# Adaptive-norm transformer layer with top-k and stick-breaking attention and squared-ReLU feed-forward

A Trainium2 kernel in Tile, and a series of changes to it. Each change is traced through the code, then its result is given.

The kernel computes one transformer layer over 512 tokens (four tiles of 128) and 1024 channels; `ada_dot` forms the modulation columns on VectorE from the broadcast `csilu` rows in `cb[0]`. Weights pass through three `st` tiles, are split into a high and a low part in four `whi` and four `wlo` slots, and are multiplied in three passes by `mm3` into PSUM banks of the tags `mm`, `s`, `o` and `tr`. In the attention phase `main_stream` writes the projections, and after each of its yields `tick()` advances the indexer, the `attend` tasks and their units; flags in `tens` order these tasks, and `manual_schedule` fixes the order of PE. Then a merge loop gates both branches, the `w_out` product and `residual` update `x1`, and `w_ff1`, a squared ReLU and `w_ff2` finish the layer. Tile orders the rest by the reads and writes of each tile, and the space of a closed pool passes to a later pool when its tiles are released after their last accessor.

## The inputs

The reference program's inputs, by name, type and shape:

~~~text
x: float32 [1, 512, 1024]
c: float32 [1, 1024]
w_ada: float32 [1, 1024, 6144]
b_ada: float32 [1, 6144]
g_pre_mix: float32 [1, 1024]
w_in: float32 [1, 1024, 5704]
w_up_a: float32 [1, 512, 1024]
w_up_b: float32 [1, 512, 1024]
w_out: float32 [1, 1024, 1024]
g_post_mix: float32 [1, 1024]
g_pre_ffn: float32 [1, 1024]
w_ff1: float32 [1, 1024, 4096]
w_ff2: float32 [1, 4096, 1024]
g_post_ffn: float32 [1, 1024]
~~~

## The kernel

This version passes the check below.

~~~python
from contextlib import ExitStack
import concourse.bass as bass
import concourse.tile as tile
from concourse import mybir
from concourse.masks import make_identity
F32 = mybir.dt.float32
F32R = mybir.dt.float32r
BF16 = mybir.dt.bfloat16
AF = mybir.ActivationFunctionType
ALU = mybir.AluOpType
AX = mybir.AxisListType
P = 128
D = 1024
L = 512
NT = L // P
KT = D // P
HD = 64
NH = 8
FF = 4096
MF = FF // P
TOPK = 128
EPS = 1e-6
VA1 = 512 - HD - NH
VREST = (512 - VA1 + 512) // 2
V_CUTS = ((0, 3), (3, 6), (6, 8))
IDX_SCALE = (HD ** -0.5) * (NH ** -0.5)
QK_SCALE = HD ** -0.5
FILL = -3.0e38
SENT = -3.4e38
OFF = -1.0e30
ISC0 = (0, 0, 256, 640)
MSK0 = (0, 128, 384, 768)
PT_STRIDE = 384
PT_WORDS = 3 * PT_STRIDE + L
WBUF = 4
LAST = 4
EARLY = 4
EVAC = 3
ORDER = "bbggbggbaagggg"
AHEAD = 2
ROWS = 6
IDX_GAP = 1
TOP_GAP = (1, 1, 1)
LAG_A, LAG_B, V_LAG = 3, 4, 2
GAP_A = (1, 2, 2, 2)
GAP_B = (1, 2, 2, 2)
MANUAL = {mybir.EngineType.PE}
BANKS = {"mm": 2, "s": 3, "o": 1, "tr": 2}
WARM = (0, 0, 12, 50)
def layer_kernel(tc, x, ada, vecs, rope, w_first, w_v, w_b, w_a, w_gate, w_up, w_out, w_ff1, w_ff2, out):
    nc = tc.nc
    es = ExitStack()
    with es:
        per = es.enter_context(tc.tile_pool(name="per", bufs=1))
        psum = es.enter_context(tc.tile_pool(name="psum", bufs=2, space=bass.MemoryType.PSUM))
        cnt = [0]
        def uid(name):
            cnt[0] += 1
            return f"{name}_{cnt[0]}"
        csilu = per.tile([P, KT], F32, name="csilu")
        vec = per.tile([P, 88], F32, name="vec")
        nc.sync.dma_start(vec, vecs)
        ropet = per.tile([P, NT, 16], F32, name="ropet")
        nc.scalar.dma_start(ropet, rope)
        identr = per.tile([P, P], F32R, name="identr")
        identb = per.tile([P, P], BF16, name="identb")
        with tc.tile_pool(name="eye", bufs=1) as eye:
            ident0 = eye.tile([P, P], F32, name="ident0")
            make_identity(nc, ident0)
            nc.vector.tensor_copy(identr, ident0)
            nc.vector.tensor_copy(identb, ident0)
        ident = identr.bitcast(F32)
        strict = per.tile([P, P], BF16, name="strict")
        nc.gpsimd.memset(strict, 0.0)
        nc.gpsimd.affine_select(out=strict, in_=strict, pattern=[[-1, P]], compare_op=ALU.is_gt,
                                fill=OFF, base=0, channel_multiplier=1)
        zero = per.tile([P, 1], F32, name="zero")
        nc.gpsimd.memset(zero, 0.0)
        eps = per.tile([P, 1], F32, name="eps")
        nc.gpsimd.memset(eps, EPS)
        mod = per.tile([P, 48], F32, name="mod")
        g1 = per.tile([P, KT], F32, name="g1")
        g2 = per.tile([P, KT], F32, name="g2")
        ga = per.tile([P, 2 * KT], F32, name="ga")
        def stage(src, w=D):
            st = per.tile([P, D], F32, name=uid("st"), tag="st", bufs=3)
            nc.sync.dma_start(st[:, :w], src)
            return st
        def split(dst_hi, dst_lo, src):
            nc.scalar.activation(dst_hi, src, AF.Copy)
            nc.vector.tensor_tensor(dst_lo, src, dst_hi.bitcast(F32), op=ALU.subtract)
        wmore = []
        turn, wturn = [0], [0]
        def wload(src, w=D):
            st = stage(src, w)
            pool, tag, nb = per, "", WBUF
            if wmore:
                wturn[0] = (wturn[0] + 1) % (WBUF + 1)
                if wturn[0] == 0:
                    pool, tag, nb = wmore[0], "x", 1
            hi = pool.tile([P, D], F32R, name=uid("whi"), tag="whi" + tag, bufs=nb)
            lo = pool.tile([P, D], F32R, name=uid("wlo"), tag="wlo" + tag, bufs=nb)
            split(hi[:, :w], lo[:, :w], st[:, :w])
            return hi, lo
        def scaled_gain(dst, j, g0):
            nc.vector.scalar_tensor_tensor(dst, mod[:, j:j + 1], 1.0, vec[:, g0:g0 + 1], op0=ALU.add, op1=ALU.mult)
        def gated_gain(i, j, g0):
            nc.vector.tensor_tensor(ga[:, i:i + 1], mod[:, j:j + 1], vec[:, g0:g0 + 1], op=ALU.mult)
        def bank(tag, dt=F32):
            return psum.tile([P, 512], dt, name=uid(tag), tag=tag, bufs=BANKS[tag])
        def mm(o, lhsT, rhs, start, stop):
            nc.tensor.matmul(o, lhsT, rhs, start=start, stop=stop)
        def mm3(o, s_hi, s_lo, m_hi, m_lo, first, last):
            mm(o, s_hi, m_hi, first, False)
            mm(o, s_hi, m_lo, False, False)
            mm(o, s_lo, m_hi, False, last)
        cb = []
        def rows_of(dst, cols, copy):
            for i in range(2):
                ps = bank("tr")
                for j in range(4):
                    k = 4 * i + j
                    nc.tensor.transpose(ps[:, j * P:(j + 1) * P], cols[:, k:k + 1].to_broadcast([P, P]), ident)
                copy(dst[:, i * 512:(i + 1) * 512], ps)
        def small(w=1):
            return per.tile([P, w], F32, name=uid("sm"), tag=f"small{w}", bufs=12 if w == 1 else 4)
        def rstd_of(parts):
            r = parts[0]
            if len(parts) == 2:
                r = small()
                nc.vector.tensor_tensor(r, parts[0], parts[1], op=ALU.add)
            nc.scalar.activation(r, r, AF.Sqrt, scale=1.0 / D, bias=eps)
            nc.vector.reciprocal(r, r)
            return r
        flip = [0]
        def evac(dst, src):
            flip[0] += 1
            if flip[0] % EVAC:
                nc.scalar.activation(dst, src, AF.Copy)
            else:
                nc.vector.tensor_copy(dst, src)
        h_es = ExitStack()
        hpool = h_es.enter_context(tc.tile_pool(name="hT", bufs=1))
        hTh = [hpool.tile([P, L], F32R, name=f"hTh{k}") for k in range(KT)]
        hTl = [hpool.tile([P, L], F32R, name=f"hTl{k}") for k in range(KT)]
        u_es = ExitStack()
        up = u_es.enter_context(tc.tile_pool(name="u8", bufs=1))
        def slot(name, dt=F32, a=4):
            t = up.tile([P, 2048], dt, name=uid(name), tag="u8", bufs=6)
            return t.rearrange("p (a b) -> p a b", a=a)
        def half_slot(name, dt=F32):
            return up.tile([P, 1024], dt, name=uid(name), tag="u4", bufs=4)
        s_es = ExitStack()
        sp = s_es.enter_context(tc.tile_pool(name="start", bufs=1, side="right"))
        def first_ada(j):
            st = sp.tile([P, D], F32, name=uid("sa"), tag="sa", bufs=6)
            nc.sync.dma_start(st, ada[j])
            return st
        def ada_dot(j, st):
            nc.vector.tensor_tensor_reduce(out=st, in0=st, in1=cb[0], scale=1.0, scalar=vec[:, j:j + 1],
                                           op0=ALU.mult, op1=ALU.add, accum_out=mod[:, j:j + 1])
        def ada_cols(j):
            ada_dot(j, stage(ada[j]))
        xs = [slot(f"xs{i}", a=2) for i in range(2)]
        xv = x.rearrange("(t p) d -> t p d", p=P)
        for t in range(NT):
            nc.sync.dma_start(xs[t // 2][:, t % 2, :], xv[t])
        m_es = ExitStack()
        m_es.enter_context(tc.manual_schedule(engines={mybir.EngineType.DVE, mybir.EngineType.Activation, mybir.EngineType.PE}))
        ccol = vec[:, 80:88]
        nc.scalar.activation(csilu, ccol, AF.Sigmoid)
        nc.vector.tensor_tensor(csilu, csilu, ccol, op=ALU.mult)
        warm = small()
        nc.scalar.activation(warm, csilu[:, 0:1], AF.Sqrt, scale=0.0, bias=eps)
        cb.append(sp.tile([P, D], F32, name="cb"))
        rows_of(cb[0], csilu, nc.vector.tensor_copy)
        junk = sp.tile([P, D], BF16, name="junk")
        for t in range(NT):
            xt = xs[t // 2][:, t % 2, :]
            ss = small()
            nc.scalar.activation(junk, xt, AF.Square, accum_out=ss)
            r = rstd_of([ss])
            nc.vector.tensor_scalar(xt, xt, r, None, op0=ALU.mult)
        qi = slot("qi")
        acc_q = [None, bank("mm"), bank("mm"), bank("s")]
        acc_k = [bank("s"), bank("s"), bank("o"), bank("tr")]
        wfirst = {}
        def prepare(k):
            sc, sh = first_ada(8 + k), first_ada(k)
            st = stage(w_first[k])
            ada_dot(8 + k, sc)
            ada_dot(k, sh)
            scaled_gain(g1[:, k:k + 1], 8 + k, 48 + k)
            pt = bank("tr")
            for t in range(NT):
                nc.tensor.transpose(pt[:, t * P:(t + 1) * P], xs[t // 2][:, t % 2, k * P:(k + 1) * P], ident)
                for _ in range(WARM[t] if k == 0 else 0):
                    mm(acc_k[3][:, :P], identb, identb, True, True)
            hi = per.tile([P, D], F32R, name=uid("whi"), tag="whi", bufs=WBUF)
            lo = per.tile([P, D], F32R, name=uid("wlo"), tag="wlo", bufs=WBUF)
            split(hi, lo, st)
            hf = sp.tile([P, L], F32, name=uid("hf"), tag="hf", bufs=2)
            nc.scalar.activation(hf, pt, AF.Identity, scale=g1[:, k:k + 1], bias=mod[:, k:k + 1])
            split(hTh[k], hTl[k], hf)
            wfirst[k] = hi, lo
        prepare(0)
        for k in range(KT):
            if k + 1 < KT:
                prepare(k + 1)
            hi, lo = wfirst[k]
            for acc, cs in ((acc_q, slice(0, 512)), (acc_k, slice(512, D))):
                for t in range(NT):
                    if acc[t] is not None:
                        ts = slice(t * P, (t + 1) * P)
                        mm3(acc[t], hTh[k][:, ts], hTl[k][:, ts], hi[:, cs], lo[:, cs], k == 0, k == KT - 1)
        m_es.close()
        isc = slot("isc", a=1)[:, 0]
        kw = isc[:, 1152:1152 + NT * (HD + NH)].rearrange("p (t d) -> p t d", t=NT)
        for t in range(1, NT):
            nc.scalar.activation(qi[:, t - 1], acc_q[t], AF.Copy)
        va = slot("va")
        def first_out(t, ps):
            nc.vector.tensor_copy(kw[:, t, :HD], ps[:, :HD])
            nc.vector.tensor_scalar(kw[:, t, HD:], ps[:, HD:HD + NH], IDX_SCALE, None, op0=ALU.mult)
            nc.scalar.activation(va[:, t, :VA1], ps[:, HD + NH:], AF.Copy)
        for t in range(NT):
            first_out(t, acc_k[t])
        s_es.close()
        t_es = ExitStack()
        tp = t_es.enter_context(tc.tile_pool(name="tmp", bufs=1, side="right"))
        def row(name, dt=F32):
            return tp.tile([P, 512], dt, name=uid(name), tag="row", bufs=ROWS)
        def pt_tile(e):
            return tp.tile([P, PT_WORDS], F32, name=uid("pT"), tag=f"pT{e}")
        def do_rope(v, nh, t0=0):
            nt = NT - t0
            co = ropet[:, t0:, None, 0:8].to_broadcast([P, nt, nh, 8])
            si = ropet[:, t0:, None, 8:16].to_broadcast([P, nt, nh, 8])
            n = nt * nh * 8
            v1, v2 = v[:, :, :, 0:8], v[:, :, :, 8:16]
            ra, rb = row("ra"), row("rb")
            a, b, d, e = (r[:, i * 256:i * 256 + n].rearrange("p (t h d) -> p t h d", t=nt, h=nh)
                          for r in (ra, rb) for i in range(2))
            nc.vector.tensor_tensor(a, v1, co, op=ALU.mult)
            nc.vector.tensor_tensor(b, v2, si, op=ALU.mult)
            nc.vector.tensor_tensor(d, v2, co, op=ALU.mult)
            nc.vector.tensor_tensor(e, v1, si, op=ALU.mult)
            nc.vector.tensor_tensor(v1, a, b, op=ALU.subtract)
            nc.vector.tensor_tensor(v2, d, e, op=ALU.add)
        def q_parts(src):
            s = tp.tile([P, NT, 2, HD], F32R, name=uid("qs"), tag="qs")
            nt = src.shape[1]
            split(s[:, NT - nt:, 0, :], s[:, NT - nt:, 1, :], src)
            return s
        def k_parts(src):
            s = tp.tile([P, NT, 3, HD], F32R, name=uid("ks"), tag="ks")
            split(s[:, :, 0, :], s[:, :, 1, :], src)
            nc.scalar.activation(s[:, :, 2, :], s[:, :, 0, :].bitcast(F32), AF.Copy)
            return s
        def q_pair():
            return tp.tile([P, 2, L], F32R, name=uid("qT"), tag="qT", bufs=2)
        def k_pair():
            return tp.tile([P, 4, L], F32R, name=uid("kT"), tag="kT", bufs=2)
        def turned(dst, s, i, t0=0):
            ps = bank("tr", F32R)
            for t in range(t0, NT):
                nc.tensor.transpose(ps[:, t * P:(t + 1) * P], s[:, t, i:i + 2].rearrange("p a d -> p (a d)"), identr)
            evac(dst[:, t0 * P:], ps[:, t0 * P:].bitcast(F32))
        def scores(q, kk, b, more=False):
            n = max(256, (b + 1) * P)
            ps = bank("s")
            mm(ps[:, :n], q[:, b * P:(b + 1) * P], kk[:, 0, :n], True, False)
            mm(ps[:, :n], q[:, b * P:(b + 1) * P], kk[:, 1, :n], False, not more)
            return ps
        mask = tp.tile([P, 1280], BF16, name="mask")
        nc.gpsimd.memset(mask[:, :P], 0.0)
        nc.gpsimd.affine_select(out=mask[:, :P], in_=mask[:, :P], pattern=[[-1, P]], compare_op=ALU.is_ge,
                                fill=OFF, base=0, channel_multiplier=1)
        tasks = []
        now = [0]
        tens = {}
        def spawn(gen, delay=0):
            tasks.append([now[0] + delay, gen])
        def tick():
            now[0] += 1
            for task in list(tasks):
                if task[0] <= now[0]:
                    try:
                        task[0] = now[0] + next(task[1])
                    except StopIteration:
                        tasks.remove(task)
        def indexer():
            do_rope(kw[:, :, None, :HD], 1)
            s = k_parts(kw[:, :, :HD])
            do_rope(qi[:, :NT - 1].rearrange("p t (h d) -> p t h d", h=NH), NH, 1)
            yield 2
            kk = tp.tile([P, 2, L], F32R, name="kTi")
            for i in range(2):
                turned(kk[:, i], s, i)
            head = lambda h: q_parts(qi[:, :NT - 1, h * HD:(h + 1) * HD])
            s = head(0)
            yield 2
            prev = None
            for h in range(NH + 1):
                q = None
                if h < NH:
                    q = tp.tile([P, L], F32R, name=uid("qTi"), tag="qTi", bufs=2)
                    turned(q, s, 0, 1)
                    if h + 1 < NH:
                        s = head(h + 1)
                    yield 1
                if prev is not None:
                    for b in range(1, NT):
                        n = (b + 1) * P
                        ps = scores(prev, kk, b)
                        r = row("rel")
                        nc.scalar.activation(r[:, :n], ps[:, :n], AF.Relu)
                        dst = isc[:, ISC0[b]:ISC0[b] + n]
                        w = kw[:, b, HD + h - 1:HD + h]
                        if h == 1:
                            nc.vector.tensor_scalar(dst, r[:, :n], w, None, op0=ALU.mult)
                        else:
                            nc.vector.scalar_tensor_tensor(dst, r[:, :n], w, dst, op0=ALU.mult, op1=ALU.add)
                    yield IDX_GAP
                prev = q
            for b in range(1, NT):
                dg = isc[:, ISC0[b] + b * P:ISC0[b] + (b + 1) * P]
                nc.gpsimd.affine_select(out=dg, in_=dg, pattern=[[-1, P]], compare_op=ALU.is_ge,
                                        fill=FILL, base=0, channel_multiplier=1)
            for i in range(TOPK // 8):
                for b in range(1, NT):
                    cur = isc[:, ISC0[b]:ISC0[b] + (b + 1) * P]
                    m8 = small(8)
                    nc.vector.max(out=m8, in_=cur)
                    nc.vector.match_replace(out=cur, in_to_replace=m8, in_values=cur, imm_value=SENT)
                    yield TOP_GAP[b - 1]
            for b in range(1, NT):
                n = (b + 1) * P
                nc.vector.tensor_scalar(mask[:, MSK0[b]:MSK0[b] + n], isc[:, ISC0[b]:ISC0[b] + n],
                                        -3.3e38, OFF, op0=ALU.is_gt, op1=ALU.mult)
            tens["mask"] = True
        def unit(hp, b, qk, v_src, rows, pT, lag, close):
            n = (b + 1) * P
            ps = [rows(qk[e][0], qk[e][1], b) for e in range(2)]
            yield lag
            while hp and f"v{rows.__name__}{hp - 1}" not in tens:
                yield 1
            for e in range(2):
                tr = bank("tr")
                for j in range(b + 1):
                    nc.tensor.transpose(tr[:, j * P:(j + 1) * P], ps[e][:, j * P:(j + 1) * P], ident)
                src = tr[:, :n].rearrange("p (j q) -> p j q", q=P)
                if b * P + (b + 1) * PT_STRIDE <= PT_WORDS:
                    dst = pT[e][:, b * P:b * P + (b + 1) * PT_STRIDE].rearrange("p (j q) -> p j q", q=PT_STRIDE)
                    evac(dst[:, :, :P], src)
                else:
                    dst = pT[e][:, b * P:b * P + b * PT_STRIDE].rearrange("p (j q) -> p j q", q=PT_STRIDE)
                    evac(dst[:, :, :P], src[:, :b])
                    evac(pT[e][:, b * P + b * PT_STRIDE:b * P + b * PT_STRIDE + P], src[:, b])
            if b < NT - 1:
                return
            yield V_LAG
            o = bank("o")
            for j in range(NT):
                for e in range(2):
                    h = 2 * hp + e
                    mm(o[e * HD:(e + 1) * HD, j * P:], v_src[:, j, h * HD:(h + 1) * HD],
                       pT[e][:, j * PT_STRIDE + j * P:j * PT_STRIDE + L], j == 0, j == NT - 1)
            close(hp, o)
            tens[f"v{rows.__name__}{hp}"] = True
        def attend(key, v_src, rows, lag, gap, close):
            for hp in range(NH // 2):
                while f"{key}{hp}" not in tens:
                    yield 1
                pT = [pt_tile(e) for e in range(2)]
                for b in range(NT):
                    spawn(unit(hp, b, tens[f"{key}{hp}"], v_src, rows, pT, lag, close))
                    yield gap[b]
        def rows_a(q, kk, b):
            n = (b + 1) * P
            ps = scores(q, kk, b)
            nm, sm = small(), small()
            p = row("p")
            nc.vector.tensor_tensor_reduce(out=p[:, :n], in0=ps[:, :n], in1=mask[:, MSK0[b]:MSK0[b] + n], scale=-1.0,
                                           scalar=3.0e38, op0=ALU.add, op1=ALU.min, accum_out=nm)
            nc.scalar.activation(p[:, :n], p[:, :n], AF.Exp, scale=-1.0, bias=nm, accum_out=sm)
            nc.vector.reciprocal(sm, sm)
            nc.vector.tensor_scalar(p[:, :n], p[:, :n], sm, None, op0=ALU.mult)
            return p
        def rows_b(q, kk, b):
            n = (b + 1) * P
            ps = scores(q, kk, b, True)
            mm(ps[:, b * P:n], identb, strict, False, True)
            a, be = row("a"), row("be")
            nc.scalar.activation(a[:, :n], ps[:, :n], AF.Sigmoid, scale=-1.0)
            nc.scalar.activation(be[:, :n], ps[:, :n], AF.Sigmoid)
            nc.vector.tensor_tensor_scan(a[:, n - 1::-1], a[:, n - 1::-1], zero.to_broadcast([P, n]), 1.0,
                                         op0=ALU.mult, op1=ALU.add)
            nc.vector.tensor_tensor(be[:, :n - 1], be[:, :n - 1], a[:, 1:n], op=ALU.mult)
            return be
        srcs = [(w_v[g, i, :, :(k1 - k0) * VREST], (k1 - k0) * VREST) for g in range(2) for i, (k0, k1) in enumerate(V_CUTS)]
        feeds = {"b": iter(w_b[i] for i in range(8)), "g": iter(w_gate[i] for i in range(8)), "a": iter(w_a[i] for i in range(8))}
        for kind in ORDER:
            srcs += [(next(feeds[kind]), D) for _ in range({"b": 2, "g": 1, "a": 4}[kind])]
        ready = []
        def wnext(i=[0]):
            while len(ready) < min(len(srcs), i[0] + 1 + AHEAD):
                ready.append(wload(*srcs[len(ready)]))
            i[0] += 1
            return ready[i[0] - 1]
        def cols_T(w):
            hi, lo = w
            ps = bank("mm")
            for k in range(KT):
                cs = slice(k * P, (k + 1) * P)
                mm3(ps, hi[:, cs], lo[:, cs], hTh[k], hTl[k], k == 0, k == KT - 1)
                if k % 2 and k < KT - 1:
                    yield
            return ps
        def pair_b(hp):
            qq = q_pair()
            kk = k_pair()
            ps = yield from cols_T(wnext())
            for e in range(2):
                r, o = slice(e * HD, (e + 1) * HD), slice((1 - e) * HD, (2 - e) * HD)
                nc.scalar.activation(qq[r, e], ps[r], AF.Copy, scale=QK_SCALE)
                nc.vector.scalar_tensor_tensor(qq[o, e], ps[r], QK_SCALE, qq[r, e].bitcast(F32), op0=ALU.mult, op1=ALU.subtract)
            yield
            ps = yield from cols_T(wnext())
            for e in range(2):
                r, o = slice(e * HD, (e + 1) * HD), slice((1 - e) * HD, (2 - e) * HD)
                nc.scalar.activation(kk[r, 2 * e], ps[r], AF.Copy)
                nc.scalar.activation(kk[o, 2 * e + 1], ps[r], AF.Copy)
                nc.vector.tensor_tensor(kk[r, 2 * e + 1], ps[r], kk[r, 2 * e].bitcast(F32), op=ALU.subtract)
                evac(kk[o, 2 * e], kk[r, 2 * e + 1].bitcast(F32))
            yield
            tens[f"b{hp}"] = [(qq[:, e], kk[:, 2 * e:2 * e + 2]) for e in range(2)]
        def project(dst, scale):
            ws = [wnext(), wnext()]
            for t in range(NT):
                ts = slice(t * P, (t + 1) * P)
                ps = bank("mm")
                for k in range(KT):
                    hi, lo = ws[k // 4]
                    cs = slice((k % 4) * 256, (k % 4 + 1) * 256)
                    mm3(ps[:, :256], hTh[k][:, ts], hTl[k][:, ts], hi[:, cs], lo[:, cs], k == 0, k == KT - 1)
                    if k == 3:
                        yield
                nc.scalar.activation(dst[:, t], ps[:, :256], AF.Copy, scale=scale)
                if t == NT - 1:
                    do_rope(dst.rearrange("p t (h d) -> p t h d", h=4), 4)
                yield
        def project_v(g, outs):
            ws = [wnext() for _ in V_CUTS]
            for t in range(NT):
                ts = slice(t * P, (t + 1) * P)
                ps = bank("mm")
                for i, (k0, k1) in enumerate(V_CUTS):
                    hi, lo = ws[i]
                    for k in range(k0, k1):
                        cs = slice((k - k0) * VREST, (k - k0 + 1) * VREST)
                        mm3(ps[:, :VREST], hTh[k][:, ts], hTl[k][:, ts], hi[:, cs], lo[:, cs], k == 0, k == KT - 1)
                        if k == 3:
                            yield
                for dst, d0, s0, w in outs:
                    nc.scalar.activation(dst[:, t, d0:d0 + w], ps[:, s0:s0 + w], AF.Copy)
                yield
        def prep_a(g):
            qa, ka = tens[f"p{g}"]
            for hp in (2 * g, 2 * g + 1):
                while hp > 1 and f"vrows_a{hp - 2}" not in tens:
                    yield 1
                q, kk = q_pair(), k_pair()
                for e in range(2):
                    cs = slice((hp % 2) * P + e * HD, (hp % 2) * P + (e + 1) * HD)
                    qs, ks = q_parts(qa[:, :, cs]), k_parts(ka[:, :, cs])
                    yield 2
                    turned(q[:, e], qs, 0)
                    for i in range(2):
                        turned(kk[:, 2 * e + i], ks, i)
                    yield 1
                while "mask" not in tens or "vrows_b3" not in tens:
                    yield 1
                tens[f"a{hp}"] = [(q[:, e], kk[:, 2 * e:2 * e + 2]) for e in range(2)]
        def main_stream():
            vb = tens["vb"]
            r = 512 - VA1
            yield from project_v(0, ((va, VA1, 0, r), (vb, 0, r, VREST - r)))
            yield from project_v(1, ((vb, VREST - r, 0, VREST),))
            nb = ng = na = 0
            for kind in ORDER:
                if kind == "b":
                    yield from pair_b(nb)
                    nb += 1
                elif kind == "g":
                    ps = yield from cols_T(wnext())
                    nc.scalar.activation(tens["sga"][ng // 4][:, ng % 4], ps, AF.Copy)
                    ng += 1
                    yield
                else:
                    qa = half_slot("qa").rearrange("p (t d) -> p t d", t=NT)
                    ka = half_slot("ka").rearrange("p (t d) -> p t d", t=NT)
                    yield from project(qa, QK_SCALE)
                    yield from project(ka, 1.0)
                    tens[f"p{na}"] = (qa, ka)
                    spawn(prep_a(na))
                    na += 1
        def close_b(hp, o):
            if "ob" not in tens:
                tens["ob"] = slot("ob")
            nc.scalar.activation(tens["ob"][:, hp], o, AF.Copy)
        def close_a(hp, o):
            if "oah" not in tens:
                tens["oah"], tens["oal"] = slot("oah", F32R), slot("oal", F32R)
            split(tens["oah"][:, hp], tens["oal"][:, hp], o)
        tens["vb"] = slot("vb")
        tens["sga"] = [slot("sga") for _ in range(2)]
        order_es = ExitStack()
        order_es.enter_context(tc.manual_schedule(engines=MANUAL))
        spawn(indexer())
        spawn(attend("b", tens["vb"], rows_b, LAG_B, GAP_B, close_b))
        spawn(attend("a", va, rows_a, LAG_A, GAP_A, close_a))
        for _ in main_stream():
            tick()
        while tasks:
            tick()
        order_es.close()
        t_es.close()
        m_es = ExitStack()
        mp = m_es.enter_context(tc.tile_pool(name="merged", bufs=1, side="right"))
        mgh = [mp.tile([P, L], F32R, name=f"mgh{m}") for m in range(KT)]
        mgl = [mp.tile([P, L], F32R, name=f"mgl{m}") for m in range(KT)]
        obh = [half_slot("obh", F32R).rearrange("p (a b) -> p a b", a=2) for _ in range(2)]
        obl = [half_slot("obl", F32R).rearrange("p (a b) -> p a b", a=2) for _ in range(2)]
        obh, obl = ([t[:, i] for t in o for i in range(2)] for o in (obh, obl))
        for i in range(4):
            split(obh[i], obl[i], tens["ob"][:, i])
        oah, oal = ([tens[n][:, i] for i in range(4)] for n in ("oah", "oal"))
        cb[0] = mp.tile([P, D], F32, name="cb2")
        rows_of(cb[0], csilu, evac)
        def drain(gen):
            while True:
                try:
                    next(gen)
                except StopIteration as e:
                    return e.value
        gsl = slot("mrg")
        for m in range(KT):
            pg = drain(cols_T(wload(w_gate[KT + m])))
            sgb, ta = gsl[:, 2 * (m % 2)], gsl[:, 2 * (m % 2) + 1]
            nc.scalar.activation(sgb, pg, AF.Sigmoid)
            hi, lo = wload(w_up[m])
            pa, pb = bank("s"), bank("s")
            for ps, oh, ol, c0 in ((pb, obh, obl, 512), (pa, oah, oal, 0)):
                for k in range(4):
                    cs = slice(c0 + k * P, c0 + (k + 1) * P)
                    mm3(ps, hi[:, cs], lo[:, cs], oh[k], ol[k], k == 0, k == 3)
            nc.vector.tensor_tensor(sgb, pb, sgb, op=ALU.mult)
            sga = tens["sga"][m // 4][:, m % 4]
            nc.scalar.activation(sga, sga, AF.Sigmoid)
            nc.vector.tensor_tensor(ta, pa, tens["sga"][m // 4][:, m % 4], op=ALU.mult)
            nc.vector.tensor_tensor(sgb, sgb, ta, op=ALU.add)
            split(mgh[m], mgl[m], sgb)
            ada_cols(32 + m)
            scaled_gain(g2[:, m:m + 1], 32 + m, 64 + m)
            ada_cols(24 + m)
            ada_cols(16 + m)
            gated_gain(m, 16 + m, 56 + m)
            ada_cols(40 + m)
            gated_gain(KT + m, 40 + m, 72 + m)
        u_es.close()
        h_es.close()
        def residual(pool, ys, xt, gb, done_half):
            jk = pool.tile([P, 512], BF16, name=uid("jk"), tag="jk")
            yg = pool.tile([P, D], F32, name=uid("yg"), tag="yg", bufs=2)
            parts = []
            for n in range(2):
                cs = slice(n * 512, (n + 1) * 512)
                ss = small()
                nc.scalar.activation(jk, ys[n], AF.Square, accum_out=ss)
                nc.vector.tensor_tensor(yg[:, cs], ys[n], gb[:, cs], op=ALU.mult)
                parts.append(ss)
            r = rstd_of(parts)
            for n in range(2):
                cs = slice(n * 512, (n + 1) * 512)
                nc.vector.scalar_tensor_tensor(xt[:, cs], yg[:, cs], r, xt[:, cs], op0=ALU.mult, op1=ALU.add)
                done_half(n, cs)
        x1p = es.enter_context(tc.tile_pool(name="x1p", bufs=1))
        x1 = [x1p.tile([P, D], F32, name=f"x1_{t}") for t in range(NT)]
        for t in range(NT):
            nc.gpsimd.dma_start(x1[t], xv[t])
        wmore.append(x1p)
        h2_es = ExitStack()
        h2p = h2_es.enter_context(tc.tile_pool(name="h2p", bufs=1))
        h2h = h2p.tile([P, KT, L], F32R, name="h2h")
        h2l = h2p.tile([P, KT, L], F32R, name="h2l")
        w_es = ExitStack()
        wp = w_es.enter_context(tc.tile_pool(name="wres", bufs=1))
        ga1b = wp.tile([P, D], F32, name="ga1b")
        rows_of(ga1b, ga[:, :KT], evac)
        wo = []
        for k in range(KT):
            if k < WBUF:
                wo.append(wload(w_out[k]))
            else:
                st = stage(w_out[k])
                hi = wp.tile([P, D], F32R, name=f"woh{k}")
                lo = wp.tile([P, D], F32R, name=f"wol{k}")
                split(hi, lo, st)
                wo.append((hi, lo))
        for t in range(NT):
            ts = slice(t * P, (t + 1) * P)
            tag = ("mm", "s")[t % 2]
            ys = [bank(tag), bank(tag)]
            for n in range(2):
                cs = slice(n * 512, (n + 1) * 512)
                for k in range(KT):
                    hi, lo = wo[k]
                    mm3(ys[n], mgh[k][:, ts], mgl[k][:, ts], hi[:, cs], lo[:, cs], k == 0, k == KT - 1)
            sq = []
            def half_sq(n, cs):
                jk = wp.tile([P, 512], BF16, name=uid("jk"), tag="jk")
                ss = small()
                nc.scalar.activation(jk, x1[t][:, cs], AF.Square, accum_out=ss)
                sq.append(ss)
            residual(wp, ys, x1[t], ga1b, half_sq)
            r = rstd_of(sq)
            xn = wp.tile([P, D], F32, name=uid("xn"), tag="yg", bufs=2)
            for n in range(2):
                nc.vector.tensor_scalar(xn[:, n * 512:(n + 1) * 512], x1[t][:, n * 512:(n + 1) * 512], r, None, op0=ALU.mult)
                pt = bank("tr")
                for i in range(4):
                    k = 4 * n + i
                    nc.tensor.transpose(pt[:, i * P:(i + 1) * P], xn[:, k * P:(k + 1) * P], ident)
                hf = wp.tile([P, 4, P], F32, name=uid("h2f"), tag="h2f", bufs=2)
                ks = slice(4 * n, 4 * n + 4)
                nc.vector.tensor_tensor(hf, pt.rearrange("p (a b) -> p a b", a=4),
                                        g2[:, ks].unsqueeze(2).to_broadcast([P, 4, P]), op=ALU.mult)
                nc.vector.tensor_tensor(hf, hf, mod[:, 24 + 4 * n:28 + 4 * n].unsqueeze(2).to_broadcast([P, 4, P]), op=ALU.add)
                split(h2h[:, ks, ts], h2l[:, ks, ts], hf)
        w_es.close()
        m_es.close()
        u2p = es.enter_context(tc.tile_pool(name="u2p", bufs=1, side="right"))
        u2 = [u2p.tile([P, L], F32, name=f"u2_{m}") for m in range(MF)]
        f2p = es.enter_context(tc.tile_pool(name="f2p", bufs=1, side="right"))
        ga2b = f2p.tile([P, D], F32, name="ga2b")
        def ff1(m, w, t0, t1):
            hi, lo = w
            turn[0] += 1
            ps = bank(("mm", "s", "o", "mm", "s", "s")[turn[0] % 6])
            cs = slice(t0 * P, t1 * P)
            for k in range(KT):
                ws = slice(k * P, (k + 1) * P)
                mm3(ps[:, cs], hi[:, ws], lo[:, ws], h2h[:, k, cs], h2l[:, k, cs], k == 0, k == KT - 1)
            nc.scalar.activation(u2[m][:, cs], ps[:, cs], AF.Relu)
            nc.vector.tensor_tensor(u2[m][:, cs], u2[m][:, cs], u2[m][:, cs], op=ALU.mult)
        ws = [wload(w_ff1[m]) for m in range(EARLY)]
        for h in range(2):
            for m in range(EARLY):
                ff1(m, ws[m], 2 * h, 2 * h + 2)
        for m in range(EARLY, MF):
            ff1(m, wload(w_ff1[m]), 0, NT)
        rows_of(ga2b, ga[:, KT:], evac)
        accs = [[bank(a), bank(b)] for a, b in (("tr", "tr"), ("mm", "mm"), ("s", "s"), ("s", "o"))]
        def ff2(t, k, uw, ns):
            (uh, ul), (hi, lo) = uw
            ts = slice(t * P, (t + 1) * P)
            f, l = k == 0, k == MF - 1
            for s, w, first, last in ((uh, hi, f, False), (uh, lo, False, False), (ul, hi, False, l)):
                for n in ns:
                    mm(accs[t][n], s[:, ts], w[:, n * 512:(n + 1) * 512], first, last)
        def operands(k):
            w = wload(w_ff2[k])
            uh = f2p.tile([P, L], F32R, name=uid("uh"), tag="uh", bufs=5)
            ul = f2p.tile([P, L], F32R, name=uid("ul"), tag="ul", bufs=5)
            split(uh, ul, u2[k])
            return (uh, ul), w
        for k in range(MF - LAST):
            uw = operands(k)
            for t in range(NT):
                ff2(t, k, uw, (0, 1))
        uws = [operands(k) for k in range(MF - LAST, MF)]
        ov = out.rearrange("(t p) d -> t p d", p=P)
        for t in range(NT):
            for n in range(2):
                for i in range(LAST):
                    ff2(t, MF - LAST + i, uws[i], (n,))
            def store(n, cs):
                (nc.sync, nc.scalar)[n].dma_start(ov[t][:, cs], x1[t][:, cs])
            residual(f2p, accs[t], x1[t], ga2b, store)
        h2_es.close()
_OUT = ((L, D), "float32")
def _tiles(w, cols=P):
    import numpy as np
    k, n = w.shape
    return np.ascontiguousarray(
        w.reshape(k // P, P, n // cols, cols).transpose(2, 1, 0, 3).reshape(n // cols, P, (k // P) * cols))
def _quads(w):
    import numpy as np
    return np.ascontiguousarray(w.reshape(2, 4, P, 256).transpose(0, 2, 1, 3).reshape(2, P, D))
def _layout(inputs):
    import numpy as np
    a = {k: np.asarray(v) for k, v in inputs.items()}
    w_in = a["w_in"][0]
    cut = np.cumsum([0, 512, 512, 512, 512, 512, 512, 512, 64, 8, 1024, 1024])
    qa, ka, va, qb, kb, vb, qi, ki, wi, gta, gtb = (w_in[:, cut[i]:cut[i + 1]] for i in range(11))
    first = np.concatenate([qi, ki, wi, va[:, :VA1]], axis=1).reshape(KT, P, D)
    rest = np.concatenate([va[:, VA1:], vb], axis=1).reshape(KT, P, 2, VREST)
    w_v = np.zeros((2, 3, P, 3 * VREST), np.float32)
    for g in range(2):
        for i, (k0, k1) in enumerate(V_CUTS):
            w_v[g, i, :, :(k1 - k0) * VREST] = rest[k0:k1, :, g].transpose(1, 0, 2).reshape(P, (k1 - k0) * VREST)
    cols = lambda v: v.reshape(-1, P).T
    vecs = np.concatenate([cols(a["b_ada"][0]), cols(a["g_pre_mix"][0]), cols(a["g_post_mix"][0]),
                           cols(a["g_pre_ffn"][0]), cols(a["g_post_ffn"][0]),
                           cols(a["c"][0])], axis=1)
    pos = np.arange(L, dtype=np.float32)
    inv = (np.float32(500000.0) ** (-np.arange(0, 16, 2, dtype=np.float32) / np.float32(16))).astype(np.float32)
    ang = pos[:, None] * inv[None, :]
    rope = np.concatenate([np.cos(ang), np.sin(ang)], axis=1).reshape(NT, P, 16).transpose(1, 0, 2)
    arrays = {
        "x": a["x"][0],
        "ada": a["w_ada"][0].T.reshape(48, P, D),
        "vecs": vecs,
        "rope": rope,
        "w_first": first,
        "w_v": w_v,
        "w_b": np.stack([_tiles(qb), _tiles(kb)], axis=1).reshape(8, P, D),
        "w_a": np.concatenate([_quads(w[:, g * 256:(g + 1) * 256]) for g in range(2) for w in (qa, ka)], axis=0),
        "w_gate": np.concatenate([_tiles(gta), _tiles(gtb)], axis=0),
        "w_up": np.concatenate([_tiles(a["w_up_a"][0]), _tiles(a["w_up_b"][0])], axis=2),
        "w_out": a["w_out"][0].reshape(KT, P, D),
        "w_ff1": _tiles(a["w_ff1"][0]),
        "w_ff2": a["w_ff2"][0].reshape(MF, P, D),
    }
    return {k: np.ascontiguousarray(v) for k, v in arrays.items()}
def kernel(**inputs):
    import numpy as np
    import concourse.bacc as bacc
    from concourse.bass_utils import run_bass_kernel_spmd
    arrays = _layout(inputs)
    nc = bacc.Bacc("TRN2", target_bir_lowering=False, num_devices=1)
    feeds, args = {}, []
    for name, v in arrays.items():
        feeds[f"in_{name}_dram"] = v
        args.append(nc.dram_tensor(f"in_{name}_dram", v.shape, mybir.dt.from_np(v.dtype), kind="ExternalInput").ap())
    args.append(nc.dram_tensor("out_0_dram", _OUT[0], mybir.dt.from_np(np.dtype(_OUT[1])), kind="ExternalOutput").ap())
    with tile.TileContext(nc) as tc:
        layer_kernel(tc, *args)
    r = run_bass_kernel_spmd(nc, [feeds], core_ids=[0])
    return r.results[0]["out_0_dram"].reshape(1, L, D)
~~~

## The check

Each version is built for the chip and then run in the instruction-level simulator with its race detector on. The run must end, and the outputs must be finite and agree with the reference within bounds. A version can fail by a data race (a PSUM bank conflict among them), a semaphore race, a deadlock, NaN or inf, wrong values, a read of memory that it has not written, or a refusal by the build. The simulator fills memory that was never written with NaN and refuses most reads of bytes that still belong to an earlier tile. Tile gives a tile its slot at its first write; tiles of one tag take their slots in the order in which the code first writes them, while other ready work may be reordered; a deadlock over slots is found when the kernel is built.

## Change 1, to the kernel above

~~~diff
--- before.py
+++ after.py
@@ -35,16 +35,16 @@
 WBUF = 4
 LAST = 4
 EARLY = 4
-EVAC = 3
-ORDER = "bbggbggbaagggg"
-AHEAD = 2
+EVAC = 8
+ORDER = "bbgbgbggaagggg"
+AHEAD = 1
 ROWS = 6
-IDX_GAP = 1
+IDX_GAP = 2
 TOP_GAP = (1, 1, 1)
-LAG_A, LAG_B, V_LAG = 3, 4, 2
+LAG_A, LAG_B, V_LAG, QK_LAG = 4, 4, 4, 3
 GAP_A = (1, 2, 2, 2)
-GAP_B = (1, 2, 2, 2)
-MANUAL = {mybir.EngineType.PE}
+GAP_B = (2, 2, 2, 2)
+MANUAL = set()
 BANKS = {"mm": 2, "s": 3, "o": 1, "tr": 2}
 WARM = (0, 0, 12, 50)
 def layer_kernel(tc, x, ada, vecs, rope, w_first, w_v, w_b, w_a, w_gate, w_up, w_out, w_ff1, w_ff2, out):
@@ -372,6 +372,7 @@
             for hp in range(NH // 2):
                 while f"{key}{hp}" not in tens:
                     yield 1
+                yield QK_LAG
                 pT = [pt_tile(e) for e in range(2)]
                 for b in range(NT):
                     spawn(unit(hp, b, tens[f"{key}{hp}"], v_src, rows, pT, lag, close))
@@ -402,6 +403,9 @@
         feeds = {"b": iter(w_b[i] for i in range(8)), "g": iter(w_gate[i] for i in range(8)), "a": iter(w_a[i] for i in range(8))}
         for kind in ORDER:
             srcs += [(next(feeds[kind]), D) for _ in range({"b": 2, "g": 1, "a": 4}[kind])]
+        for m in range(KT):
+            srcs += [(w_gate[KT + m], D), (w_up[m], D)]
+        srcs += [(w_out[k], D) for k in range(WBUF)]
         ready = []
         def wnext(i=[0]):
             while len(ready) < min(len(srcs), i[0] + 1 + AHEAD):
@@ -516,7 +520,8 @@
         tens["vb"] = slot("vb")
         tens["sga"] = [slot("sga") for _ in range(2)]
         order_es = ExitStack()
-        order_es.enter_context(tc.manual_schedule(engines=MANUAL))
+        if MANUAL:
+            order_es.enter_context(tc.manual_schedule(engines=MANUAL))
         spawn(indexer())
         spawn(attend("b", tens["vb"], rows_b, LAG_B, GAP_B, close_b))
         spawn(attend("a", va, rows_a, LAG_A, GAP_A, close_a))
@@ -546,10 +551,10 @@
                     return e.value
         gsl = slot("mrg")
         for m in range(KT):
-            pg = drain(cols_T(wload(w_gate[KT + m])))
+            pg = drain(cols_T(wnext()))
             sgb, ta = gsl[:, 2 * (m % 2)], gsl[:, 2 * (m % 2) + 1]
             nc.scalar.activation(sgb, pg, AF.Sigmoid)
-            hi, lo = wload(w_up[m])
+            hi, lo = wnext()
             pa, pb = bank("s"), bank("s")
             for ps, oh, ol, c0 in ((pb, obh, obl, 512), (pa, oah, oal, 0)):
                 for k in range(4):
@@ -566,8 +571,6 @@
             ada_cols(24 + m)
             ada_cols(16 + m)
             gated_gain(m, 16 + m, 56 + m)
-            ada_cols(40 + m)
-            gated_gain(KT + m, 40 + m, 72 + m)
         u_es.close()
         h_es.close()
         def residual(pool, ys, xt, gb, done_half):
@@ -587,8 +590,6 @@
                 done_half(n, cs)
         x1p = es.enter_context(tc.tile_pool(name="x1p", bufs=1))
         x1 = [x1p.tile([P, D], F32, name=f"x1_{t}") for t in range(NT)]
-        for t in range(NT):
-            nc.gpsimd.dma_start(x1[t], xv[t])
         wmore.append(x1p)
         h2_es = ExitStack()
         h2p = h2_es.enter_context(tc.tile_pool(name="h2p", bufs=1))
@@ -601,7 +602,7 @@
         wo = []
         for k in range(KT):
             if k < WBUF:
-                wo.append(wload(w_out[k]))
+                wo.append(wnext())
             else:
                 st = stage(w_out[k])
                 hi = wp.tile([P, D], F32R, name=f"woh{k}")
@@ -609,14 +610,24 @@
                 split(hi, lo, st)
                 wo.append((hi, lo))
         for t in range(NT):
+            nc.sync.dma_start(x1[t], xv[t])
+        yt = [[bank(a), bank(b)] for a, b in (("mm", "mm"), ("s", "s"))]
+        def w_out_part(t, n, k):
+            ts, cs = slice(t * P, (t + 1) * P), slice(n * 512, (n + 1) * 512)
+            hi, lo = wo[k]
+            mm3(yt[t][n], mgh[k][:, ts], mgl[k][:, ts], hi[:, cs], lo[:, cs], k == 0, k == KT - 1)
+        for k in range(KT):
+            for t in range(2):
+                for n in range(2):
+                    w_out_part(t, n, k)
+        for t in range(NT):
             ts = slice(t * P, (t + 1) * P)
-            tag = ("mm", "s")[t % 2]
-            ys = [bank(tag), bank(tag)]
-            for n in range(2):
-                cs = slice(n * 512, (n + 1) * 512)
-                for k in range(KT):
-                    hi, lo = wo[k]
-                    mm3(ys[n], mgh[k][:, ts], mgl[k][:, ts], hi[:, cs], lo[:, cs], k == 0, k == KT - 1)
+            if t > 1:
+                yt.append([bank(a) for a in ("so", ("mm", "mm"))[t - 2]])
+                for n in range(2):
+                    for k in range(KT):
+                        w_out_part(t, n, k)
+            ys = yt[t]
             sq = []
             def half_sq(n, cs):
                 jk = wp.tile([P, 512], BF16, name=uid("jk"), tag="jk")
@@ -644,6 +655,8 @@
         u2 = [u2p.tile([P, L], F32, name=f"u2_{m}") for m in range(MF)]
         f2p = es.enter_context(tc.tile_pool(name="f2p", bufs=1, side="right"))
         ga2b = f2p.tile([P, D], F32, name="ga2b")
+        cb[0] = f2p.tile([P, D], F32, name="cb3")
+        rows_of(cb[0], csilu, evac)
         def ff1(m, w, t0, t1):
             hi, lo = w
             turn[0] += 1
@@ -660,6 +673,10 @@
                 ff1(m, ws[m], 2 * h, 2 * h + 2)
         for m in range(EARLY, MF):
             ff1(m, wload(w_ff1[m]), 0, NT)
+            if m % 2 and m >= MF - 2 * KT:
+                i = (m - MF + 2 * KT) // 2
+                ada_cols(40 + i)
+                gated_gain(KT + i, 40 + i, 72 + i)
         rows_of(ga2b, ga[:, KT:], evac)
         accs = [[bank(a), bank(b)] for a, b in (("tr", "tr"), ("mm", "mm"), ("s", "s"), ("s", "o"))]
         def ff2(t, k, uw, ns):
~~~

The change streams the second gate, `w_up` and first `w_out` weights through `wnext`, retunes the attention schedule without manual PE order, interleaves two token tiles of the `w_out` product, and moves the last `ada_cols` into the `w_ff1` loop. Two things are to be checked: whether `cb[0]` holds the `csilu` rows in live memory at each `ada_dot`, and whether each `wnext()` returns the weights its caller multiplies.

`cb[0]` is set three times. `cb` in `sp` serves the sixteen `ada_dot` calls of `prepare`, all written before `s_es.close()`. `cb2` in `mp` serves `ada_cols(32 + m)`, `ada_cols(24 + m)` and `ada_cols(16 + m)`; `mp` ends later, at `m_es.close()`. `cb3` in `f2p`, open to the end, is filled from `csilu` in `per` before the `w_ff1` loop. The moved calls fall on m = 17, 19 to 31, so i runs 0 to 7, and `rows_of(ga2b, ga[:, KT:], evac)` follows them. Each read meets a filled tile of an open pool.

`srcs` holds 6 value loads, 24 entries from `ORDER` (four `b` of two, eight `g`, two `a` of four), eight pairs `w_gate[KT + m]`, `w_up[m]`, then `w_out[0]` to `w_out[3]`. `main_stream` calls `wnext()` 30 times, the merge loop 16 times in that alternation and `wo` 4 times, so each call returns its own weight.

The interleaved `w_out` sums of two token tiles use four separate banks, two `mm` and two `s`, so no start flag touches another sum. The `x1` loads stand before the first `residual`. In the attention phase `QK_LAG` 3 leaves two units open in branch `b`, which need five `row` tiles, and three in branch `a`, six `p` rows, which is `ROWS`; with `MANUAL` empty a younger unit's waiting score holds up no transpose of an older unit that returns a row.

Verdict: it passes the check.

Result: the version passed the check.

## Change 2, on top of change 1

~~~diff
--- before.py
+++ after.py
@@ -590,6 +590,8 @@
                 done_half(n, cs)
         x1p = es.enter_context(tc.tile_pool(name="x1p", bufs=1))
         x1 = [x1p.tile([P, D], F32, name=f"x1_{t}") for t in range(NT)]
+        for t in range(NT):
+            nc.gpsimd.dma_start(x1[t], xv[t])
         wmore.append(x1p)
         h2_es = ExitStack()
         h2p = h2_es.enter_context(tc.tile_pool(name="h2p", bufs=1))
@@ -610,24 +612,14 @@
                 split(hi, lo, st)
                 wo.append((hi, lo))
         for t in range(NT):
-            nc.sync.dma_start(x1[t], xv[t])
-        yt = [[bank(a), bank(b)] for a, b in (("mm", "mm"), ("s", "s"))]
-        def w_out_part(t, n, k):
-            ts, cs = slice(t * P, (t + 1) * P), slice(n * 512, (n + 1) * 512)
-            hi, lo = wo[k]
-            mm3(yt[t][n], mgh[k][:, ts], mgl[k][:, ts], hi[:, cs], lo[:, cs], k == 0, k == KT - 1)
-        for k in range(KT):
-            for t in range(2):
-                for n in range(2):
-                    w_out_part(t, n, k)
-        for t in range(NT):
             ts = slice(t * P, (t + 1) * P)
-            if t > 1:
-                yt.append([bank(a) for a in ("so", ("mm", "mm"))[t - 2]])
-                for n in range(2):
-                    for k in range(KT):
-                        w_out_part(t, n, k)
-            ys = yt[t]
+            tag = ("mm", "s")[t % 2]
+            ys = [bank(tag), bank(tag)]
+            for n in range(2):
+                cs = slice(n * 512, (n + 1) * 512)
+                for k in range(KT):
+                    hi, lo = wo[k]
+                    mm3(ys[n], mgh[k][:, ts], mgl[k][:, ts], hi[:, cs], lo[:, cs], k == 0, k == KT - 1)
             sq = []
             def half_sq(n, cs):
                 jk = wp.tile([P, 512], BF16, name=uid("jk"), tag="jk")
~~~

The change loads `x1` through the gpsimd queue right after its tiles are declared, and computes the `w_out` product one token tile at a time in `mm` or `s` banks. Two things are to be checked: whether each `x1[t]` load lands after earlier users of those bytes and before `half_sq` reads it, and whether both `ys` banks finish accumulating before `residual` reads them.

`hpool` and later `x1p` each stand right behind `per` in SBUF, so the four 4 KiB `x1` tiles cover the eight 2 KiB `hTh` tiles. The last readers of `hTh` are the `cols_T` matmuls of the merge loop. The DMA is the first write of `x1[t]`, so it takes the slot only when those readers have released it. The first reader is the `scalar_tensor_tensor` in `residual`, which Tile makes wait for the DMA's full count; the Trainium skill's page "DMA: Bandwidth & Descriptors" says only that count means all data landed. `half_sq` is called after that instruction and reads what it wrote. Both ends are ordered.

Each `ys` bank receives 24 matmuls, three for each of eight `k`, with start on the first and stop on the last. `AF.Square` and `tensor_tensor` read the bank after all 24 and depend on them. Token tiles 0 and 1 hold two `mm` and two `s` banks. Tile 2 waits for the `mm` readers of tile 0, which need nothing from tile 2, and tile 3 likewise waits on tile 1's `s` readers.

Verdict: it passes the check.

Result: the version passed the check.

## Change 3, to the kernel above

~~~diff
--- before.py
+++ after.py
@@ -41,7 +41,7 @@
 ROWS = 6
 IDX_GAP = 1
 TOP_GAP = (1, 1, 1)
-LAG_A, LAG_B, V_LAG = 3, 4, 2
+LAG_A, LAG_B, V_LAG, QK_LAG = 3, 4, 2, 2
 GAP_A = (1, 2, 2, 2)
 GAP_B = (1, 2, 2, 2)
 MANUAL = {mybir.EngineType.PE}
@@ -372,6 +372,7 @@
             for hp in range(NH // 2):
                 while f"{key}{hp}" not in tens:
                     yield 1
+                yield QK_LAG
                 pT = [pt_tile(e) for e in range(2)]
                 for b in range(NT):
                     spawn(unit(hp, b, tens[f"{key}{hp}"], v_src, rows, pT, lag, close))
@@ -402,6 +403,8 @@
         feeds = {"b": iter(w_b[i] for i in range(8)), "g": iter(w_gate[i] for i in range(8)), "a": iter(w_a[i] for i in range(8))}
         for kind in ORDER:
             srcs += [(next(feeds[kind]), D) for _ in range({"b": 2, "g": 1, "a": 4}[kind])]
+        for m in range(KT):
+            srcs += [(w_gate[KT + m], D), (w_up[m], D)]
         ready = []
         def wnext(i=[0]):
             while len(ready) < min(len(srcs), i[0] + 1 + AHEAD):
@@ -546,10 +549,10 @@
                     return e.value
         gsl = slot("mrg")
         for m in range(KT):
-            pg = drain(cols_T(wload(w_gate[KT + m])))
+            pg = drain(cols_T(wnext()))
             sgb, ta = gsl[:, 2 * (m % 2)], gsl[:, 2 * (m % 2) + 1]
             nc.scalar.activation(sgb, pg, AF.Sigmoid)
-            hi, lo = wload(w_up[m])
+            hi, lo = wnext()
             pa, pb = bank("s"), bank("s")
             for ps, oh, ol, c0 in ((pb, obh, obl, 512), (pa, oah, oal, 0)):
                 for k in range(4):
~~~

The change adds a `QK_LAG` delay before each head pair in `attend` and takes the second gate and `w_up` weights of the merge loop from `wnext`. Two things are to be checked: whether the written PE order with the delay lets every `row` tile and `s` bank be released, and whether `srcs` lists the weights in the order the merge loop consumes them.

`tens["b0"]` exists at tick 25, so with `QK_LAG` the first pair's units start at ticks 28, 29, 31 and 33, and `LAG_B` puts their transposes at 32, 33, 35 and 37; within a tick the older unit runs first. At most three units are open. Two hold four `be` rows; the third adds a `be`, its second `a` (VectorE frees the first) and a last `be`, the seventh row, which waits and keeps one `s` bank. The next attention instructions on PE are the first unit's transposes at tick 32, with no score before them. They read finished rows, use two `tr` banks and return two rows. The value matmuls at 39 precede the next pair's transposes at 41. In branch `a`, `LAG_A` 3 keeps two units open, four `p` rows. The order advances.

`srcs` gets `w_gate[KT + m]`, `w_up[m]` for m = 0 to 7 behind 30 entries. `main_stream` takes exactly 30: six value loads, eight `b`, eight `g`, eight `a`. The merge loop calls `wnext()` for the gate, then for `w_up`, in each pass, so order and count agree.

Verdict: it passes the check.

Result: the version passed the check.

## Change 4, on top of change 1

~~~diff
--- before.py
+++ after.py
@@ -551,10 +551,10 @@
                     return e.value
         gsl = slot("mrg")
         for m in range(KT):
-            pg = drain(cols_T(wnext()))
+            pg = drain(cols_T(wload(w_gate[KT + m])))
             sgb, ta = gsl[:, 2 * (m % 2)], gsl[:, 2 * (m % 2) + 1]
             nc.scalar.activation(sgb, pg, AF.Sigmoid)
-            hi, lo = wnext()
+            hi, lo = wload(w_up[m])
             pa, pb = bank("s"), bank("s")
             for ps, oh, ol, c0 in ((pb, obh, obl, 512), (pa, oah, oal, 0)):
                 for k in range(4):
@@ -571,6 +571,8 @@
             ada_cols(24 + m)
             ada_cols(16 + m)
             gated_gain(m, 16 + m, 56 + m)
+            ada_cols(40 + m)
+            gated_gain(KT + m, 40 + m, 72 + m)
         u_es.close()
         h_es.close()
         def residual(pool, ys, xt, gb, done_half):
~~~

The change loads the merge loop's gate and `w_up` weights directly with `wload` again, and computes modulation columns 40 to 47 in that loop as well as in the `w_ff1` loop. Two things are to be checked: whether the `wnext()` calls that fill `wo` return `w_out` weights, and whether the repeated `ada_cols` and `gated_gain` leave the same values in `mod` and `ga`.

`srcs` is unchanged: 30 entries for `main_stream`, 16 for the merge loop as pairs `w_gate[KT + m]`, `w_up[m]`, and `w_out[0]` to `w_out[3]` last, at 46 to 49. `wnext` returns `ready[i[0] - 1]`, so what comes back depends only on how many calls went before. `main_stream` makes 30 calls. The merge loop now calls `wload` and makes none. The four calls that fill `wo` are therefore calls 31 to 34 and return entries 30 to 33: `w_gate[8]`, `w_up[0]`, `w_gate[9]`, `w_up[1]`. Each is a [128, 1024] pair like `w_out[k]`, so nothing refuses it, and `w_out_part` multiplies the merged rows of k = 0 to 3 by the wrong matrices.

The merge loop fills `mod` columns 40 to 47 from `cb2`, and the `w_ff1` loop fills them again from `cb3`. Both hold `csilu` rows, and `ada[40 + i]`, `vec` and the formula are the same, so `mod` and `ga` keep their values. The fault in `wo` remains: half of the `w_out` product is wrong, and it enters `x1` and the output.

Verdict: it gives wrong values.

Result: the version gave wrong values.

~~~text
output 0 (1, 512, 1024): relative error 5.258e-01 (under 2e-2 is asked for); farthest at (0, 236, 840): -4.915640354156494 for 2.2253477573394775
~~~

## Change 5, on top of change 1

~~~diff
--- before.py
+++ after.py
@@ -372,7 +372,6 @@
             for hp in range(NH // 2):
                 while f"{key}{hp}" not in tens:
                     yield 1
-                yield QK_LAG
                 pT = [pt_tile(e) for e in range(2)]
                 for b in range(NT):
                     spawn(unit(hp, b, tens[f"{key}{hp}"], v_src, rows, pT, lag, close))
~~~

The change removes the `yield QK_LAG` in `attend`, so each head pair's units are spawned as soon as its `tens` entry exists. Two things are to be checked: whether each pair's `pT` writes still follow the previous pair's value matmuls, and whether the `row` tiles and `s` banks can all be released with units starting earlier.

The tags `pT0` and `pT1` have one slot each, taken at the first `evac`. A unit with `hp` above 0 stays in `while hp and f"v{rows.__name__}{hp - 1}" not in tens` before its transposes, and that flag is set behind the previous pair's eight value matmuls and `close`. For the first `a` pair, `prep_a` sets `tens["a0"]` only when `vrows_b3` exists. Each new `pT` write thus comes after the old readers in the code, and its slot waits for them.

`row` slots go out in code order, so the oldest open unit gets its rows before any younger one. Its transposes read these and `ident` and write `tr` banks, whose `evac` goes to the `pT` slot settled above. The tightest place is the second `a` pair: units start at ticks 96, 97, 99 and 101, and the flag comes at 102, so eight `p` rows meet six slots. The last two wait for the first unit's transposes, which need nothing of theirs. A score waiting for an `s` bank does not hold up those transposes on PE, because `MANUAL` is empty. Rows and banks return.

Verdict: it passes the check.

Result: the version passed the check.

## Change 6, on top of change 2

~~~diff
--- before.py
+++ after.py
@@ -35,16 +35,16 @@
 WBUF = 4
 LAST = 4
 EARLY = 4
-EVAC = 8
-ORDER = "bbgbgbggaagggg"
+EVAC = 4
+ORDER = "bbgbbaagggggg"
 AHEAD = 1
-ROWS = 6
+ROWS = 5
 IDX_GAP = 2
 TOP_GAP = (1, 1, 1)
-LAG_A, LAG_B, V_LAG, QK_LAG = 4, 4, 4, 3
-GAP_A = (1, 2, 2, 2)
+LAG_A, LAG_B, V_LAG, QK_LAG = 3, 3, 4, 2
+GAP_A = (2, 2, 2, 2)
 GAP_B = (2, 2, 2, 2)
-MANUAL = set()
+MANUAL = {mybir.EngineType.PE}
 BANKS = {"mm": 2, "s": 3, "o": 1, "tr": 2}
 WARM = (0, 0, 12, 50)
 def layer_kernel(tc, x, ada, vecs, rope, w_first, w_v, w_b, w_a, w_gate, w_up, w_out, w_ff1, w_ff2, out):
@@ -520,8 +520,7 @@
         tens["vb"] = slot("vb")
         tens["sga"] = [slot("sga") for _ in range(2)]
         order_es = ExitStack()
-        if MANUAL:
-            order_es.enter_context(tc.manual_schedule(engines=MANUAL))
+        order_es.enter_context(tc.manual_schedule(engines=MANUAL))
         spawn(indexer())
         spawn(attend("b", tens["vb"], rows_b, LAG_B, GAP_B, close_b))
         spawn(attend("a", va, rows_a, LAG_A, GAP_A, close_a))
~~~

The change retunes the attention schedule, with a new `ORDER`, five `row` buffers, shorter lags and PE order fixed by `manual_schedule`. Two things are to be checked: whether the written PE order can always advance with `ROWS` at 5, and whether the `g` entries of `ORDER` write every part of `sga` that the merge loop reads.

`tens["b0"]` exists at tick 25, and with `QK_LAG` 2 and `GAP_B` 2 the first units start at ticks 28, 30, 32 and 34; `LAG_B` 3 puts their transposes at 31, 33, 35 and 37. Two units are open at most. The older holds two `be` rows; the younger needs a `be`, an `a` and a second `be`, since its first `a` is freed by VectorE. That is five rows, equal to `ROWS`, and each unit's transposes stand on PE before the score of the second unit after it. The written order advances.

`ORDER` is `"bbgbbaagggggg"`: one `g`, then six, seven in all. `main_stream` writes `tens["sga"][ng // 4][:, ng % 4]` for `ng` 0 to 6, which is all four blocks of the first `sga` tile and blocks 0 to 2 of the second. The merge loop runs m = 0 to 7, and at m = 7 `nc.scalar.activation(sga, sga, AF.Sigmoid)` reads block 3 of the second tile. No line writes that block, so the simulator refuses the read. On a chip the gate would be computed from whatever the `u8` slot held.

Verdict: it reads memory that it has not written, or goes out of bounds.

Result: the version read memory that it had not written, or went out of bounds.

~~~text
RuntimeError: Attempt to read data for sbuf tensor sga_78_606 (id: 98) accessed memory that's uninitialized
~~~

## Change 7, on top of change 2

~~~diff
--- before.py
+++ after.py
@@ -35,16 +35,16 @@
 WBUF = 4
 LAST = 4
 EARLY = 4
-EVAC = 8
-ORDER = "bbgbgbggaagggg"
-AHEAD = 1
+EVAC = 3
+ORDER = "bbggbggbaagggg"
+AHEAD = 2
 ROWS = 6
-IDX_GAP = 2
+IDX_GAP = 1
 TOP_GAP = (1, 1, 1)
-LAG_A, LAG_B, V_LAG, QK_LAG = 4, 4, 4, 3
+LAG_A, LAG_B, V_LAG, QK_LAG = 3, 4, 2, 2
 GAP_A = (1, 2, 2, 2)
-GAP_B = (2, 2, 2, 2)
-MANUAL = set()
+GAP_B = (1, 2, 2, 2)
+MANUAL = {mybir.EngineType.PE}
 BANKS = {"mm": 2, "s": 3, "o": 1, "tr": 2}
 WARM = (0, 0, 12, 50)
 def layer_kernel(tc, x, ada, vecs, rope, w_first, w_v, w_b, w_a, w_gate, w_up, w_out, w_ff1, w_ff2, out):
~~~

The change sets `EVAC`, `ORDER`, `AHEAD` and the gaps and lags to new values, with `QK_LAG` at 2, and fixes the PE order through `MANUAL`. Two things are to be checked: whether the PE order written by the tasks can finish with the `row`, `s` and `tr` buffers available, and whether loading two weights ahead fits the `whi` and `wlo` slots up to the `w_out` loads.

`tens["b0"]` exists at tick 25; after `QK_LAG` the units start at ticks 28, 29, 31 and 33 and are transposed at 32, 33, 35 and 37, the older task first within a tick. The indexer's last scores fall at tick 20. The third unit finds four `be` rows held; its own second `be` would be the seventh row, so it waits and keeps one of three `s` banks. PE has no other score before the first unit's transposes at 32, which fill two `tr` banks and return two rows. Value matmuls at 39 stand before the next pair's transposes at 41, so `evac` finds `pT` free. In branch `a`, `LAG_A` 3 leaves two units open, four `p` rows. PE's order completes.

With `AHEAD` 2, call i loads entry i + 2, and in the merge loop its slot is that of entry i - 2, used one pass earlier. The last pass loads `w_out[0]` and `w_out[1]`; `wo` then loads `w_out[2]` and `w_out[3]` with `wturn` 1 and 2, into the slots of the last gate and `w_up`. In `project_v` a fifth weight waits for the first, whose matmuls do not need it. Four slots suffice.

Verdict: it passes the check.

Result: the version passed the check.

## Change 8, on top of change 3

~~~diff
--- before.py
+++ after.py
@@ -405,6 +405,7 @@
             srcs += [(next(feeds[kind]), D) for _ in range({"b": 2, "g": 1, "a": 4}[kind])]
         for m in range(KT):
             srcs += [(w_gate[KT + m], D), (w_up[m], D)]
+        srcs += [(w_out[k], D) for k in range(WBUF)]
         ready = []
         def wnext(i=[0]):
             while len(ready) < min(len(srcs), i[0] + 1 + AHEAD):
@@ -519,7 +520,8 @@
         tens["vb"] = slot("vb")
         tens["sga"] = [slot("sga") for _ in range(2)]
         order_es = ExitStack()
-        order_es.enter_context(tc.manual_schedule(engines=MANUAL))
+        if MANUAL:
+            order_es.enter_context(tc.manual_schedule(engines=MANUAL))
         spawn(indexer())
         spawn(attend("b", tens["vb"], rows_b, LAG_B, GAP_B, close_b))
         spawn(attend("a", va, rows_a, LAG_A, GAP_A, close_a))
@@ -569,8 +571,6 @@
             ada_cols(24 + m)
             ada_cols(16 + m)
             gated_gain(m, 16 + m, 56 + m)
-            ada_cols(40 + m)
-            gated_gain(KT + m, 40 + m, 72 + m)
         u_es.close()
         h_es.close()
         def residual(pool, ys, xt, gb, done_half):
@@ -604,7 +604,7 @@
         wo = []
         for k in range(KT):
             if k < WBUF:
-                wo.append(wload(w_out[k]))
+                wo.append(wnext())
             else:
                 st = stage(w_out[k])
                 hi = wp.tile([P, D], F32R, name=f"woh{k}")
@@ -663,6 +663,10 @@
                 ff1(m, ws[m], 2 * h, 2 * h + 2)
         for m in range(EARLY, MF):
             ff1(m, wload(w_ff1[m]), 0, NT)
+            if m % 2 and m >= MF - 2 * KT:
+                i = (m - MF + 2 * KT) // 2
+                ada_cols(40 + i)
+                gated_gain(KT + i, 40 + i, 72 + i)
         rows_of(ga2b, ga[:, KT:], evac)
         accs = [[bank(a), bank(b)] for a, b in (("tr", "tr"), ("mm", "mm"), ("s", "s"), ("s", "o"))]
         def ff2(t, k, uw, ns):
~~~

The change takes the first four `w_out` weights from `wnext`, makes `manual_schedule` conditional on `MANUAL`, and moves `ada_cols(40 + m)` with its `gated_gain` from the merge loop to the `w_ff1` loop. Two things are to be checked: whether `cb[0]` names a live tile when the moved `ada_dot` reads it, and whether the prefetched `w_out` tiles keep their `whi` and `wlo` slots until their matmuls.

`cb[0]` was last set to `cb2`, a tile of `mp`, and `m_es.close()` ends `mp` before the `w_ff1` loop. The moved `ada_cols(40 + i)`, at m = 17 to 31, still reads it, so `cb2` is released only after the last call. `u2p` takes the right side where `mp` stood, and writes to `u2` wait for that release. Six `ff1` calls fill three `s`, one `o` and two `mm` banks, and no `AF.Relu` into `u2` empties them. Calls seven and eight, for weights 2 and 3, get no bank. Weight 2 sits in the one `whix` slot, weights 3 to 6 in the four `whi` slots. Weight 7 needs `whix`, weight 8 needs `whi`; weights 7, 8 and 9 hold the three `st` tiles. Weight 10 has none, and `ada[40]` is staged behind weight 17. `cb2` waits for `ada[40]`, and `ada[40]` waits for `cb2`.

The `w_out` weights are entries 46 to 49 of `srcs`, and their slots are released only after their matmuls. That place holds, but the build cannot place the loop's instructions.

Verdict: it deadlocks.

Result: the version deadlocked.

~~~text
DeadlockException: Deadlock detected!
Tile whi_941_5124 (needed by I-5126, InstActivation from kernel.py::90) is waiting for a slot of tag 'whix' of pool 'x1p' (bufs=1); all of that tag's slots are held by whi_915_4797.
Tile s_926_4969 (needed by I-4970, InstMatmult from kernel.py::112) is waiting for a slot of tag 's' of pool 'psum' (bufs=3); all of that tag's slots are held by s_920_4807, s_923_4888, s_924_4915.
Tile o_927_4996 (needed by I-4997, InstMatmult from kernel.py::112) is waiting for a slot of tag 'o' of pool 'psum' (bufs=1); all of that tag's slots are held by o_921_4834.
Tile mm_931_5029 (needed by I-5030, InstMatmult from kernel.py::112) is waiting for a slot of tag 'mm' of pool 'psum' (bufs=2); all of that tag's slots are held by mm_922_4861, mm_925_4942.
[cut]
~~~
